# A change to a kernel

A Trainium2 kernel in Tile for eight cores. Each change is traced through the code before it is run; then its result is given, and at the end why.

## The inputs

From the reference program:

~~~python
D_MODEL = 1024
BATCH = 1
SEQ = 512
DEPTH = 2
GRID_W = 64
CTX_LEN = 256
N_MIXERS = 2
EXPAND = 2
D_BRANCH = EXPAND * D_MODEL
FNET_GROUPS = 8
FNET_GROUP_DIM = D_BRANCH // FNET_GROUPS
RET_QK_DIM = 256
RET_HEADS = D_MODEL // RET_QK_DIM
RET_V_DIM = D_BRANCH // RET_HEADS
RET_CHUNK = 128
RET_IN_DIM = 2 * RET_HEADS * RET_QK_DIM + 2 * D_BRANCH
ROPE_BASE = 10000.0
EPS = 1e-6
N_FNET_LAYERS = (DEPTH + 1) // 2
N_RET_LAYERS = DEPTH // 2
kernel_name = 'hybrid_fnet_retention_dit_trunk'
_drawn_inputs = setup_float32
def setup_float32(seed: int = 0) -> dict:
    key = jax.random.key(0)
    ks = jax.random.split(key, 16)
    f32 = jnp.float32
    nrm = lambda k, s: jax.random.normal(k, s, f32)
    return {
        'x': nrm(ks[0], (BATCH, SEQ, D_MODEL)),
        'c': nrm(ks[1], (BATCH, D_MODEL)),
        'ctx': nrm(ks[2], (BATCH, CTX_LEN, D_MODEL)),
        'c_ctx': nrm(ks[3], (D_MODEL,)),
        'norm_g': 1.0 + 0.02 * nrm(ks[4], (DEPTH, D_MODEL)),
        'ada_w': nrm(ks[5], (DEPTH, D_MODEL, 3 * D_MODEL)) * (0.5 * D_MODEL ** -0.5),
        'ada_b': 0.01 * nrm(ks[6], (DEPTH, 3 * D_MODEL)),
        'fnet_w_in': nrm(ks[7], (N_FNET_LAYERS, D_MODEL, 2 * D_BRANCH)) * D_MODEL ** -0.5,
        'fnet_w_out': nrm(ks[8], (N_FNET_LAYERS, D_BRANCH, D_MODEL)) * D_BRANCH ** -0.5,
        'ret_w_in': nrm(ks[9], (N_RET_LAYERS, D_MODEL, RET_IN_DIM)) * D_MODEL ** -0.5,
        'ret_w_out': nrm(ks[10], (N_RET_LAYERS, D_BRANCH, D_MODEL)) * D_BRANCH ** -0.5,
        'ret_decay': (-5.0 - jnp.arange(RET_HEADS, dtype=f32))[None, None, :]
                     + 0.1 * nrm(ks[11], (N_RET_LAYERS, 2, RET_HEADS)),
        'final_g': 1.0 + 0.02 * nrm(ks[12], (D_MODEL,)),
    }
def setup_float32(seed=0):
    import zlib
    import numpy as np
    out = dict(_drawn_inputs(seed))
    spreads = {}
    factors = {'norm_g': 6.865, 'ada_b': 4.977, 'final_g': 2.888}
    for name, (base, spread) in spreads.items():
        noise = np.random.default_rng([zlib.crc32(name.encode()), seed]).standard_normal(out[name].shape)
        drawn = base * np.exp(spread * noise) if base else spread * noise
        out[name] = __import__('jax').numpy.asarray(drawn.astype(out[name].dtype))
    for name, factor in factors.items():
        out[name] = (out[name] * factor).astype(out[name].dtype)
    return out
def setup_inputs():
    return {k: jnp.asarray(v).astype(jnp.bfloat16) for k, v in setup_float32(0).items()}
~~~

## The kernel

This version passes the check below.

~~~python
import numpy as np
import ml_dtypes
from concourse import mybir, bass
BF = mybir.dt.bfloat16
F32 = mybir.dt.float32
AF = mybir.ActivationFunctionType
OP = mybir.AluOpType
AX = mybir.AxisListType
G8 = [list(range(8))]
EPS = 1e-6
L, LC, D = 512, 256, 1024
ALL = ("core_a", "core_b", "hbm")
def input_shard_spec():
    return {
        "x": (None, None, ALL),
        "ctx": (None, None, ALL),
        "c": (None, ALL),
        "c_ctx": (ALL,),
        "ada_w": (None, ALL, None),
        "fnet_w_out": (None, ALL, None),
        "ret_decay": (None, None, ("core_a", "core_b")),
    }
def _rdft(n):
    l = np.arange(n)[:, None].astype(np.float64)
    kc = np.arange(n // 2 + 1)[None, :]
    ks = np.arange(1, n // 2)[None, :]
    return np.concatenate([np.cos(2 * np.pi * l * kc / n), np.sin(2 * np.pi * l * ks / n)], axis=1) / np.sqrt(n)
def _bf(a):
    return np.ascontiguousarray(a).astype(ml_dtypes.bfloat16)
def _consts():
    p = np.arange(128)
    fl = _rdft(L).reshape(4, 128, L).transpose(1, 0, 2)
    fc = _rdft(LC).reshape(2, 128, LC).transpose(1, 0, 2)
    ch = np.arange(256)[:, None].astype(np.float64)
    d = np.arange(256)[None, :]
    cd = np.concatenate([np.cos(2 * np.pi * ch * d / 256), np.sin(2 * np.pi * ch * d / 256)], axis=1) / 16.0
    cd = cd.reshape(2, 128, 512).transpose(1, 0, 2)
    ident = np.eye(128)
    rot = np.zeros((128, 128))
    rot[p[:64] + 64, p[:64]] = -1.0
    rot[p[:64], p[:64] + 64] = 1.0
    quad = (p[:, None] % 32 == p[None, :] % 32).astype(np.float64)
    small = np.concatenate([ident, rot, quad], axis=1)
    f = 10000.0 ** (-(p % 64) / 64.0)
    pos = np.arange(512)
    rope = np.zeros((8, 128, 2, 512))
    for c in range(8):
        ang = (pos // 64 if c % 2 == 0 else pos % 64)[None, :] * f[:, None]
        rope[c, :, 0], rope[c, :, 1] = np.cos(ang), np.sin(ang)
    return _bf(fl), _bf(fc), _bf(cd), _bf(small), _bf(rope)
def kernel(tc, ins, outs):
    nc = tc.nc
    fl_c, fc_c, cd_c, small_c, rope_c = _consts()
    fl_d = nc.inline_tensor(fl_c, name="k_fl")
    fc_d = nc.inline_tensor(fc_c, name="k_fc")
    cd_d = nc.inline_tensor(cd_c, name="k_cd")
    small_d = nc.inline_tensor(small_c, name="k_small")
    rope_d = nc.inline_tensor(rope_c, name="k_rope")
    out = outs[0]
    V, S, PE, G = nc.vector, nc.scalar, nc.tensor, nc.gpsimd
    ld = nc.sync.dma_start
    ET = mybir.EngineType
    order_all = {ET.PE, ET.Activation, ET.DVE, ET.Pool, ET.SP}
    with tc.sbuf_pool(name="sb", bufs=1) as sb, tc.psum_pool(name="ps", bufs=8) as pp, tc.manual_schedule(engines=order_all):
        cnt = [0]
        pairs = (("hl", "qk_all0"), ("adaw0", "Pm"), ("adaw1", "qk_all1"), ("wu0", "h1h0"), ("wz0", "h1h1"), ("fl", "h1c"),
                 ("hc", "kc_all"), ("wo0", "h1p0"), ("osrcc", "osrcb"), ("odst2", "o_all0"), ("odst0", "o_all1"),
                 ("odst1", "h1p1"), ("wi", "t1"), ("Dc2", "qkp"), ("un", "v"), ("xo", "fsrc0"), ("xn", "fsrc1"))
        share = {n: a for a, b in pairs for n in (a, b)}
        def T(shape, dt=BF, name=None):
            cnt[0] += 1
            name = name or f"t{cnt[0]}"
            return sb.tile(shape, dt, name=name, tag=share.get(name, name))
        def PS():
            return pp.tile([128, 512], F32, name="ps", tag="ps")
        def mm(o, lhsT, rhs, start, stop, **kw):
            PE.matmul(o, lhsT=lhsT, rhs=rhs, start=start, stop=stop, **kw)
        def bcast(items):
            with tc.collective(replica_groups=G8, shared_outs=[i[0] for i in items], sems=len(items)) as cc:
                ns = [cc.remote_dma_broadcast_einops(dst, src, remote_sem=sem, **{kind: pat})
                      for sem, (dst, src, kind, pat) in zip(cc.sems, items)]
                for sem, n, it in zip(cc.sems, ns, items):
                    cc.wait_inc(sem, n, acquire=[it[0]])
        AG = ("repeat", "R p f -> S p R f")
        A2A = ("rearrange", "R p S f -> S p R f")
        LNEXP = "natural_log_exp_and_others"
        def evac(eng, out_ap, ps_ap, scale=None, bias=None):
            if eng == "s":
                if scale is None:
                    S.copy(out_ap, ps_ap)
                elif bias is None:
                    S.mul(out_ap, ps_ap, scale)
                else:
                    S.activation(out_ap, ps_ap, AF.Identity, bias=bias, scale=scale)
            else:
                if scale is None:
                    V.tensor_copy(out_ap, ps_ap)
                elif bias is None:
                    V.tensor_scalar_mul(out_ap, ps_ap, scale)
                else:
                    V.tensor_scalar(out_ap, ps_ap, scale, bias, OP.mult, OP.add)
        def warm(n):
            ps = PS()
            for _ in range(n):
                mm(ps[:], ones[:], wsrc[:], True, True)
        def rsqrt(dst, src, scale, shape, nm):
            t = T([128, *shape], F32, "ln" + nm)
            S.activation(t[:], src, AF.Ln, scale=scale, bias=epst[:])
            S.activation(dst, t[:], AF.Exp, scale=-0.5)
        craw = T([128, 2], BF, "craw")
        xo = T([128, 6, 128], BF, "xo")
        adaw = [T([128, 3072], BF, f"adaw{i}") for i in range(2)]
        dec = T([128, 2], BF, "dec")
        ld(out=xo[:, 0:4], in_=ins["x"][0].rearrange("(p t) c -> p t c", t=4))
        ld(out=xo[:, 4:6], in_=ins["ctx"][0].rearrange("(p t) c -> p t c", t=2))
        S.dma_start(out=craw[:, 0:1], in_=ins["c"][0, :].rearrange("(p o) -> p o", o=1))
        ld(out=adaw[0][:], in_=ins["ada_w"][0])
        S.dma_start(out=craw[:, 1:2], in_=ins["c_ctx"][:].rearrange("(p o) -> p o", o=1))
        S.dma_start(out=dec[:], in_=ins["ret_decay"][0, :, :].rearrange("d o -> o d").to_broadcast([128, 2]))
        S.preload_act_table_set("silu_and_others")
        small = T([128, 384], BF, "small")
        ident, rot, quad = small[:, 0:128], small[:, 128:256], small[:, 256:384]
        brow = T([64, 128], BF, "brow")
        ones = T([128, 128], BF, "ones")
        epst = T([128, 1], F32, "epst")
        V.memset(ones[:], 1.0)
        wsrc = T([128, 512], BF, "wsrc")
        V.memset(wsrc[:], 0.0)
        V.memset(epst[:], EPS)
        wi = T([128, 896], mybir.dt.int32, "wi")
        G.iota(wi[:], pattern=[[1, 896]], base=-384, channel_multiplier=-1)
        pid = nc.sync.partition_id()
        pidv = V.partition_id()
        wu0 = T([128, 8, 256], BF, "wu0")
        wz0 = T([128, 8, 256], BF, "wz0")
        fl = T([128, 4, L], BF, "fl")
        fc = T([128, 2, LC], BF, "fc")
        cd = T([128, 2, 512], BF, "cd")
        wo0 = T([128, 2, D], BF, "wo0")
        wf = ins["fnet_w_in"]
        sil = T([128, 2], BF, "sil")
        S.activation(sil[:], craw[:], AF.Silu)
        S.preload_act_table_set(LNEXP)
        ssq = T([128, 6], F32, "ssq")
        ssa = T([128, 8, 6], F32, "ssa")
        junk = T([128, 128], BF, "junk")
        for t in range(6):
            V.scalar_tensor_tensor(junk[:], xo[:, t], 1.0, xo[:, t], OP.mult, OP.mult, accum_out=ssq[:, t : t + 1])
        V.memset(small[0:1, 0:2], 0.0)
        ld(out=small[:], in_=small_d[:, :])
        ld(out=wu0[:], in_=wf[0, :, bass.ds(pid * 256, 256)].rearrange("(k p) c -> p k c", p=128))
        ld(out=brow[0:48, :], in_=ins["ada_b"].rearrange("i (b p) -> (i b) p", p=128))
        ld(out=brow[48:64, :], in_=ins["norm_g"].rearrange("i (b p) -> (i b) p", p=128))
        bcast([(ssa[:], ssq[:], *AG)])
        W = T([128, 896], F32, "W")
        V.tensor_copy(W[:], wi[:])
        def ada_partial(i):
            ps = PS()
            for b in range(24):
                mm(ps[:, 2 * b : 2 * b + 2], adaw[i][:, 128 * b : 128 * b + 128], sil[:], True, True)
            return ps
        def ada_finish(i, red):
            m = T([128, 24, 2], F32, f"mod{i}")
            V.tensor_tensor(m[:], red, bia[:, 24 * i : 24 * i + 24, None].to_broadcast([128, 24, 2]), OP.add)
            V.scalar_tensor_tensor(m[:, 8:16, :], m[:, 8:16, :], 1.0, bia[:, 48 + 8 * i : 56 + 8 * i, None].to_broadcast([128, 8, 2]), OP.add, OP.mult)
            return m
        warm(3)
        psa = ada_partial(0)
        reds = T([128, 6], F32, "reds")
        V.tensor_reduce(reds[:], ssa[:].rearrange("p r f -> p f r"), AX.X, OP.add)
        rs = T([128, 6], F32, "rs")
        rsqrt(rs[:], reds[:], 1.0 / D, [6], "r0")
        xn = T([128, 6, 128], BF, "xn")
        for t in (4, 5, 0, 1, 2, 3):
            if t in (5, 1, 3):
                S.mul(xn[:, t], xo[:, t], rs[:, t : t + 1])
            else:
                V.tensor_scalar_mul(xn[:, t], xo[:, t], rs[:, t : t + 1])
        part0 = T([128, 48], F32, "part0")
        V.tensor_copy(part0[:], psa[:, 0:48])
        all0 = T([128, 8, 48], F32, "all0")
        pnc, pnl = PS(), PS()
        for t in range(2):
            mm(pnc[:, 128 * t : 128 * t + 128], xn[:, 4 + t], ident, True, True)
        for t in range(4):
            mm(pnl[:, 128 * t : 128 * t + 128], xn[:, t], ident, True, True)
        psb = PS()
        mm(psb[:, 0:64], brow[:], ident[0:64, 0:64], True, True)
        psxl, psxc = PS(), PS()
        for t in range(4):
            mm(psxl[:, 128 * t : 128 * t + 128], xo[:, t], ident, True, True)
        for t in range(2):
            mm(psxc[:, 128 * t : 128 * t + 128], xo[:, 4 + t], ident, True, True)
        warm(2)
        hs = T([128, 768], BF, "hs")
        V.tensor_copy(hs[:, 512:768].rearrange("p (q t) -> p q t", t=2), pnc[:, 0:256].rearrange("p (t q) -> p q t", t=2))
        S.copy(hs[:, 0:512].rearrange("p (q t) -> p q t", t=4), pnl[:].rearrange("p (t q) -> p q t", t=4))
        V.memset(wz0[0:1, 0, 0:2], 0.0)
        ld(out=wz0[:], in_=wf[0, :, bass.ds(pid * 256 + 2048, 256)].rearrange("(k p) c -> p k c", p=128))
        hl = T([128, 8, 512], BF, "hl")
        hc = T([128, 8, 256], BF, "hc")
        bcast([(all0[:], part0[:], *AG), (hc[:], hs[:, 512:768], *AG), (hl[:, :, 0:256], hs[:, 0:256], *AG)])
        bia = T([128, 64], F32, "bia")
        V.tensor_copy(bia[:], psb[:, 0:64])
        xsrc = T([128, 8, 96], BF, "xsrc")
        xres = T([128, 8, 96], BF, "xres")
        e2 = T([128, 2], F32, "e2")
        lg = T([128, 2], F32, "lg")
        S.activation(e2[:], dec[:], AF.Exp, scale=float(np.log(2.0)))
        S.activation(lg[:], e2[:], AF.Ln, scale=-1.0, bias=1.0)
        S.copy(xsrc[:, :, 0:32].rearrange("p s (j t) -> p s j t", t=2), psxc[:, 0:256].rearrange("p (t s j) -> p s j t", t=2, s=8))
        for h in range(2):
            v4 = psxl[:].rearrange("p (t h s j) -> p h s j t", t=4, h=2, s=8)[:, h]
            S.copy(xsrc[:, :, 32 + 32 * h : 64 + 32 * h].rearrange("p s (j t) -> p s j t", t=4), v4)
        bcast([(hl[:, :, 256:512], hs[:, 256:512], *AG), (xres[:], xsrc[:], *A2A)])
        red0 = T([128, 48], F32, "red0")
        V.tensor_reduce(red0[:], all0[:].rearrange("p r f -> p f r"), AX.X, OP.add)
        mod0 = ada_finish(0, red0[:].rearrange("p (b c) -> p b c", c=2))
        def modulate(h, c):
            for k in range(8):
                evac("vvs"[k % 3], h[:, k], h[:, k], mod0[:, 8 + k, c : c + 1], mod0[:, k, c : c + 1])
        G.memset(fc[0:1, 0, 0:2], 0.0)
        ld(out=fc[:], in_=fc_d[:, :, :])
        ld(out=cd[:], in_=cd_d[:, :, :])
        ld(out=fl[:], in_=fl_d[:, :, :])
        ld(out=wo0[:], in_=ins["fnet_w_out"][0].rearrange("(t p) c -> p t c", p=128))
        ld(out=adaw[1][:], in_=ins["ada_w"][1])
        wr = ins["ret_w_in"]
        wq1 = T([128, 8, 128], BF, "wq1")
        wk1 = T([128, 8, 128], BF, "wk1")
        wv1 = T([128, 8, 256], BF, "wv1")
        wz1 = T([128, 8, 256], BF, "wz1")
        rope = T([128, 2, 512], BF, "rope")
        ld(out=wk1[:], in_=wr[0, :, bass.ds(pid * 128 + 1024, 128)].rearrange("(k p) c -> p k c", p=128))
        ld(out=wv1[:], in_=wr[0, :, bass.ds(pid * 256 + 2048, 256)].rearrange("(k p) c -> p k c", p=128))
        ld(out=wq1[:], in_=wr[0, :, bass.ds(pid * 128, 128)].rearrange("(k p) c -> p k c", p=128))
        wo1 = T([128, 16, D], BF, "wo1")
        def ld_wo1(*ks):
            for k in ks:
                ld(out=wo1[:, k], in_=ins["ret_w_out"][0, 128 * k : 128 * k + 128, :])
        ld_wo1(0, 1)
        LN16 = float(np.log(16.0))
        b4 = T([128, 4], F32, "b4")
        V.memset(b4[:, 3:4], -LN16)
        Dc = T([128, 2, 640], F32, "Dc")
        Dc2 = T([128, 640], F32, "Dc2")
        t1 = T([128, 896], F32, "t1")
        Dl = T([128, 2, 896], F32, "Dl")
        def tables_a():
            V.tensor_scalar(b4[:, 0:1], lg[:, 0:1], 256.0, -LN16, OP.mult, OP.add)
            V.tensor_scalar(b4[:, 1:2], lg[:, 1:2], 512.0, -LN16, OP.mult, OP.add)
            V.tensor_scalar_mul(b4[:, 2:3], lg[:, 1:2], -1.0)
        def tables_b():
            S.activation(Dc[:, 0], W[:, 256:896], AF.Exp, scale=lg[:, 0:1], bias=b4[:, 0:1])
            S.activation(Dc2[:], W[:, 256:896], AF.Exp, scale=b4[:, 2:3], bias=b4[:, 1:2])
        def tables_c():
            V.tensor_scalar_mul(t1[:], W[:], lg[:, 0:1])
            V.scalar_tensor_tensor(t1[:], W[:], b4[:, 2:3], t1[:], OP.mult, OP.min)
            V.tensor_tensor(Dc[:, 0], Dc[:, 0], Dc2[:], OP.add)
        def tables_d():
            S.activation(Dl[:, 0], t1[:], AF.Exp, bias=b4[:, 3:4])
        def tables_e():
            V.scalar_tensor_tensor(Dl[:, 0, 384:512], ident, 1.0 / 16.0, Dl[:, 0, 384:512], OP.mult, OP.add)
            V.tensor_copy(Dl[:, 1, 0:768], Dl[:, 0, 128:896])
            V.tensor_copy(Dc[:, 1, 0:512], Dc[:, 0, 128:640])
        un = T([128, 6, 256], BF, "un")
        szl = T([128, 2, 512], BF, "szl")
        szc = T([128, 2, 256], BF, "szc")
        def u_pair(h, o, t, e):
            ps = PS()
            for i in range(2):
                for k in range(8):
                    mm(ps[:, 256 * i : 256 * i + 256], h[:, k, o + 128 * i : o + 128 * i + 128], wu0[:, k], k == 0, k == 7)
            evac(e, un[:, t : t + 2].rearrange("p t c -> p (t c)"), ps[:])
        def z_part(h, sz, m, n, between=None):
            ps = PS()
            for k in range(8):
                if k == 4 and between:
                    between()
                mm(ps[:, 0:n], wz0[:, k, 128 * m : 128 * m + 128], h[:, k, :], k == 0, k == 7)
            S.activation(sz[:, m], ps[:, 0:n], AF.Silu)
        def seq_dft(f, t0, nt, n, m, pt, e):
            ps = PS()
            for t in range(nt):
                mm(ps[:, 0:n], un[:, t0 + t, 128 * m : 128 * m + 128], f[:, t], t == 0, t == nt - 1)
            evac(e, pt[:, m], ps[:, 0:n])
        def ch_dft(pt, m, n, sz, gT, late=False):
            h = n // 2
            ps = PS()
            for kk in range(2):
                mm(ps[:, 0 : h + 1], cd[:, kk, 128 * m : 128 * m + 128], pt[:, kk, 0 : h + 1], kk == 0, kk == 1)
            for kk in range(2):
                mm(ps[:, h + 1 : n], cd[:, kk, 256 + 128 * m : 384 + 128 * m], pt[:, kk, h + 1 : n], kk == 0, kk == 1)
            ab = T([128, n], BF, f"ab{n}{m}")
            S.copy(ab[:], ps[:, 0:n])
            y = T([128, n], BF, f"y{n}{m}")
            V.tensor_copy(y[:, 0 : h + 1 : h], ab[:, 0 : h + 1 : h])
            V.tensor_tensor(y[:, 1:h], ab[:, 1:h], ab[:, h + 1 : n], OP.subtract)
            V.tensor_tensor(y[:, h + 1 : n][:, ::-1], ab[:, 1:h], ab[:, h + 1 : n], OP.add)
            gate = lambda: V.tensor_tensor(gT[:, m], y[:], sz[:, m], OP.mult)
            return gate if late else gate()
        def out0(gT, o, c, src, groups=(0, 1)):
            for g in groups:
                cts = range(4 * g, 4 * g + 4)
                pss = [PS() for _ in cts]
                for kk in range(2):
                    for ct, ps in zip(cts, pss):
                        mm(ps[:, 0:256], wo0[:, kk, 128 * ct : 128 * ct + 128], gT[:, kk, o : o + 256], kk == 0, kk == 1)
                for ct, ps in zip(cts, pss):
                    evac("sv"[ct % 2], src[:, :, ct, :], ps[:, 0:256].rearrange("p (s w) -> p s w", s=8), mod0[:, 16 + ct, c : c + 1])
        odst = [T([128, 8, 256], BF, f"odst{i}") for i in range(3)]
        ptl = T([128, 2, 512], BF, "ptl")
        ptc = T([128, 2, 256], BF, "ptc")
        gl = T([128, 2, 512], BF, "gl")
        gc = T([128, 2, 256], BF, "gc")
        flat2 = lambda s: s[:].rearrange("p s c w -> p s (c w)")
        modulate(hc, 1)
        u_pair(hc, 0, 4, "v")
        tables_a()
        modulate(hl[:, :, 0:256], 0)
        tables_b()
        modulate(hl[:, :, 256:512], 0)
        S.preload_act_table_set("silu_and_others")
        z_part(hc, szc, 0, 256)
        z_part(hc, szc, 1, 256)
        u_pair(hl, 0, 0, "v")
        u_pair(hl, 256, 2, "v")
        for m in range(2):
            seq_dft(fc, 4, 2, 256, m, ptc, "sv"[m])
        tables_c()
        z_part(hl, szl, 0, 512)
        for m in range(2):
            ch_dft(ptc, m, 256, szc, gc)
        for m in range(2):
            seq_dft(fl, 0, 4, 512, m, ptl, "sv"[m])
        srcc = T([128, 8, 8, 32], BF, "osrcc")
        out0(gc, 0, 1, srcc)
        ps1 = ada_partial(1)
        part1 = T([128, 48], F32, "part1")
        V.tensor_copy(part1[:], ps1[:, 0:48])
        all1 = T([128, 8, 48], F32, "all1")
        bcast([(odst[2][:], flat2(srcc), *A2A), (all1[:], part1[:], *AG)])
        ch_dft(ptl, 0, 512, szl, gl)
        fin1 = ch_dft(ptl, 1, 512, szl, gl, late=True)
        z_part(hl, szl, 1, 512)
        S.preload_act_table_set(LNEXP)
        red1 = T([128, 48], F32, "red1")
        V.tensor_reduce(red1[:], all1[:].rearrange("p r f -> p f r"), AX.X, OP.add)
        mod1 = ada_finish(1, red1[:].rearrange("p (b c) -> p b c", c=2))
        gk = T([128, 8, 32], BF, "gk")
        V.tensor_copy(gk[:], mod1[:, 16:24, 0:1].to_broadcast([128, 8, 32]))
        fin1()
        h1c = T([128, 8, 8, 32], BF, "h1c")
        h1h = [T([128, 8, 8, 32], BF, f"h1h{i}") for i in range(2)]
        h1p = [T([128, 8, 256], BF, f"h1p{i}") for i in range(3)]
        x1r = [T([128, 256], F32, f"x1r{i}") for i in range(2)]
        def x1_sum(i):
            xo_ = 0 if i == 2 else 32 + 32 * i
            ps = PS()
            mm(ps[:, 0:256].rearrange("p (k w) -> p k w", k=8), ident, xres[:, :, xo_ : xo_ + 32], True, False)
            for r in range(8):
                mm(ps[:, 0:256], ident, odst[i][:, r, :], False, r == 7)
            sq = T([128, 256], BF, f"sq1_{i}")
            S.activation(sq[:], ps[:, 0:256], AF.Square)
            return ps, sq
        def x1_scale(i, ps):
            c = 1 if i == 2 else 0
            xs = T([128, 8, 32], F32, f"xs{i}")
            V.tensor_tensor(xs[:], ps[:, 0:256].rearrange("p (k w) -> p k w", k=8), mod1[:, 8:16, c : c + 1].to_broadcast([128, 8, 32]), OP.mult)
            return xs
        def h1_scale(i, sq):
            ps2 = PS()
            for k in range(8):
                mm(ps2[:, 0:32], ones[:], sq[:, 32 * k : 32 * k + 32], k == 0, k == 7)
            rb = T([128, 32], F32, f"rb{i}")
            rsqrt(rb[:], ps2[:, 0:32], 1.0 / D, [32], f"r1{i}")
            return rb
        def h1_make(i, xs, rb):
            c = 1 if i == 2 else 0
            h1 = T([128, 8, 32], BF, f"h1_{i}")
            V.tensor_tensor(xs[:], xs[:], rb[:, None, :].to_broadcast([128, 8, 32]), OP.mult)
            V.tensor_tensor(h1[:], xs[:], mod1[:, 0:8, c : c + 1].to_broadcast([128, 8, 32]), OP.add)
            return h1
        G.memset(wz1[0:1, 0, 0:2], 0.0)
        ld(out=wz1[:], in_=wr[0, :, bass.ds(pid * 256 + 4096, 256)].rearrange("(k p) c -> p k c", p=128))
        ld(out=rope[:], in_=rope_d[bass.ds(pid, 1), :, :, :].rearrange("o p s n -> (o p) s n"))
        fg = T([128, 256], BF, "fg")
        for q in range(4):
            ld(out=fg[32 * q : 32 * q + 32, :], in_=ins["final_g"][256 * q : 256 * q + 256].rearrange("(o c) -> o c", o=1).to_broadcast([32, 256]))
        ld_wo1(2, 3, 4)
        flat = lambda a: a[:].rearrange("p r k w -> p r (k w)")
        srcA = T([128, 8, 8, 32], BF, "osrca")
        srcB = T([128, 8, 8, 32], BF, "osrcb")
        psx, sqx = x1_sum(2)
        out0(gl, 0, 0, srcA, (0,))
        rbx = h1_scale(2, sqx)
        out0(gl, 0, 0, srcA, (1,))
        h1 = h1_make(2, x1_scale(2, psx), rbx)
        out0(gl, 256, 0, srcB)
        bcast([(odst[0][:], flat2(srcA), *A2A), (flat(h1c), h1[:].rearrange("p k w -> p (k w)"), *AG), (odst[1][:], flat2(srcB), *A2A)])
        kc = T([128, 256], BF, "kc")
        kc_all = T([128, 8, 256], BF, "kc_all")
        v = T([128, 6, 256], BF, "v")
        def repack(i, src):
            V.tensor_copy(h1p[i][:].rearrange("p k (r w) -> p k r w", r=8), src[:].rearrange("p r k w -> p k r w"))
        def v_pair(i, t, between=None):
            ps = PS()
            for a in range(2):
                for k in range(8):
                    if between and (a, k) == (0, 4):
                        between()
                    mm(ps[:, 256 * a : 256 * a + 256], h1p[i][:, k, 128 * a : 128 * a + 128], wv1[:, k], k == 0, k == 7)
            evac("s", v[:, t : t + 2].rearrange("p t c -> p (t c)"), ps[:])
        gtr = T([128, 256], F32, "gtr")
        psg = PS()
        for k in range(8):
            q = k // 2
            mm(psg[32 * q : 32 * q + 32, 128 * (k % 2) : 128 * (k % 2) + 128], gk[:, k], ident, True, True, tile_position=(0, 32 * q))
        S.copy(gtr[:], psg[:, 0:256])
        X0 = x1_sum(0)
        xs0 = x1_scale(0, X0[0])
        repack(2, h1c)
        pskc = PS()
        rb0 = h1_scale(0, X0[1])
        h10 = h1_make(0, xs0, rb0)
        for k in range(8):
            mm(pskc[:, 0:256], wk1[:, k], h1c[:, :, k, :], k == 0, k == 7)
        evac("s", kc[:], pskc[:, 0:256])
        tables_d()
        X1 = x1_sum(1)
        xs1 = x1_scale(1, X1[0])
        rb1 = []
        v_pair(2, 4, between=lambda: rb1.append(h1_scale(1, X1[1])))
        h11 = h1_make(1, xs1, rb1[0])
        V.memset(wo1[0:1, 5, 0:2], 0.0)
        ld_wo1(5, 6, 7, 8)
        S.preload_act_table_set("silu_and_others")
        AGh = [(flat(h1h[i]), h[:].rearrange("p k w -> p (k w)"), *AG) for i, h in ((0, h10), (1, h11))]
        bcast([AGh[0], (kc_all[:], kc[:], *AG), AGh[1]])
        xb = [T([128, 8, 32], BF, f"xb{i}") for i in range(2)]
        for b, X in zip(xb, (X0, X1)):
            V.tensor_copy(b[:], X[0][:, 0:256].rearrange("p (k w) -> p k w", k=8))
        def x1_rows(i):
            psr = PS()
            for k in range(8):
                q = k // 2
                mm(psr[32 * q : 32 * q + 32, 128 * (k % 2) : 128 * (k % 2) + 128], xb[i][:, k], ident, True, True, tile_position=(0, 32 * q))
            V.tensor_copy(x1r[i][:], psr[:, 0:256])
        qk = T([128, 2, 2, 256], BF, "qk")
        qk_all = [T([128, 8, 512], BF, f"qk_all{i}") for i in range(2)]
        sz1 = T([128, 2, 512], BF, "sz1")
        def proj(w_, i):
            ps = PS()
            for k in range(8):
                mm(ps[:, 0:256], w_[:, k], h1h[i][:, :, k, :], k == 0, k == 7)
            qc = T([128, 256], BF)
            qs = T([128, 256], BF)
            V.tensor_tensor(qc[:], ps[:, 0:256], rope[:, 0, 256 * i : 256 * i + 256], OP.mult)
            V.tensor_tensor(qs[:], ps[:, 0:256], rope[:, 1, 256 * i : 256 * i + 256], OP.mult)
            return qc, qs
        def rope_mm(p, o):
            ps = PS()
            mm(ps[:, 0:256], ident, p[0][:], True, False)
            mm(ps[:, 0:256], rot, p[1][:], False, True)
            S.copy(o, ps[:, 0:256])
        def z1_part(i):
            ps = PS()
            for m in range(2):
                for k in range(8):
                    mm(ps[:, 256 * m : 256 * m + 256], wz1[:, k, 128 * m : 128 * m + 128], h1h[i][:, :, k, :], k == 0, k == 7)
            S.activation(sz1[:, :, 256 * i : 256 * i + 256], ps[:].rearrange("p (m n) -> p m n", m=2), AF.Silu)
        flatq = lambda i: (qk_all[i][:], qk[:, i].rearrange("p a n -> p (a n)"), *AG)
        peer = (pidv // 2) * 2 + ((pidv + 1) % 2)
        qkp = T([128, 2, 2, 256], BF, "qkp")
        kcp = T([128, 256], BF, "kcp")
        pk0 = proj(wk1, 0)
        pq0 = proj(wq1, 0)
        rope_mm(pk0, qk[:, 0, 1])
        pk1 = proj(wk1, 1)
        rope_mm(pq0, qk[:, 0, 0])
        pq1 = proj(wq1, 1)
        rope_mm(pk1, qk[:, 1, 1])
        repack(0, h1h[0])
        repack(1, h1h[1])
        z1_part(0)
        rope_mm(pq1, qk[:, 1, 0])
        bcast([flatq(0), flatq(1)])
        G.memset(wo1[0:1, 9, 0:2], 0.0)
        ld_wo1(*range(9, 16))
        v_pair(0, 0)
        tables_e()
        for i in range(2):
            x1_rows(i)
        V.tensor_copy(kcp[:], kc_all[:, bass.ds(peer, 1), :].rearrange("p o f -> p (o f)"))
        V.tensor_copy(qkp[:, 0].rearrange("p a n -> p (a n)"), qk_all[0][:, bass.ds(peer, 1), :].rearrange("p o f -> p (o f)"))
        z1_part(1)
        V.tensor_copy(qkp[:, 1].rearrange("p a n -> p (a n)"), qk_all[1][:, bass.ds(peer, 1), :].rearrange("p o f -> p (o f)"))
        Pm = T([128, 6, 512], BF, "Pm")
        def scores(i, t):
            ps = PS()
            for s_ in range(2):
                tt = t + 1 - s_
                for j, (a, ac) in enumerate(((qk, kc), (qkp, kcp))):
                    key = ac[:, 128 * (tt - 4) : 128 * (tt - 3)] if t >= 4 else a[:, tt // 2, 1, 128 * (tt % 2) : 128 * (tt % 2) + 128]
                    mm(ps[:, 256 * s_ : 256 * s_ + 256], key, a[:, i, 0], j == 0, j == 1)
            o = (256 - 128 * t if t < 4 else 0) + 256 * i
            V.tensor_tensor(Pm[:, t : t + 2, 256 * i : 256 * i + 256], ps[:].rearrange("p (s n) -> p s n", s=2), (Dl if t < 4 else Dc)[:, :, o : o + 256], OP.mult)
        fsrc = [T([128, 8, 96], BF, f"fsrc{i}") for i in range(2)]
        fdst = [T([128, 8, 96], BF, f"fdst{i}") for i in range(2)]
        order = (4, 5, 0, 1, 2, 3)
        slot = (1, 0, 3, 2, 5, 4)
        def pv(i, between=None):
            sqs = []
            for m in range(2):
                ps = PS()
                for j, t in enumerate(order):
                    mm(ps[:, 0:256], v[:, t, 128 * m : 128 * m + 128], Pm[:, slot[t], 256 * i : 256 * i + 256], j == 0, j == 5)
                sq = T([128, 256], BF, f"sqv{i}{m}")
                S.activation(sq[:], ps[:, 0:256], AF.Square)
                sqs.append(sq)
                if m == 1 and between:
                    between()
                V.tensor_tensor(fsrc[i][:, :, 32 * m : 32 * m + 32], ps[:, 0:256].rearrange("p (s w) -> p s w", s=8), sz1[:, m, 256 * i : 256 * i + 256].rearrange("p (s w) -> p s w", s=8), OP.mult)
            return sqs
        def head_ss(i, sqs):
            ps = PS()
            for m in range(2):
                mm(ps[:, 0:256], ones[:], sqs[m][:], m == 0, m == 1)
            (V.tensor_copy if i else S.copy)(fsrc[i][:, :, 64:96], ps[:, 0:256].rearrange("p (s w) -> p s w", s=8))
        hrs = []
        def head_sum(i):
            fd = fdst[i][:].rearrange("p (h a) f -> p h a f", a=2)
            hr = T([128, 4, 32], F32, f"hr{i}")
            V.tensor_tensor(hr[:], fd[:, :, 0, 64:96], fd[:, :, 1, 64:96], OP.add)
            hrs.append(hr)
        def head_rs(i):
            hrb = T([128, 4, 32], BF, f"hrb{i}")
            rsqrt(hrb[:], hrs[i][:], 1.0 / 512, [4, 32], f"h{i}")
            hrs[i] = hrb
        def head_gate(i):
            fd = fdst[i][:].rearrange("p (h a) f -> p h a f", a=2)
            gs = T([128, 4, 4, 32], BF, f"gs{i}")
            for a in range(2):
                V.tensor_tensor(gs[:, :, 2 * a : 2 * a + 2, :], fd[:, :, a, 0:64].rearrange("p h (m w) -> p h m w", m=2), hrs[i][:, :, None, :].to_broadcast([128, 4, 2, 32]), OP.mult)
            return gs
        quadf = T([128, 128], F32, "quadf")
        V.tensor_copy(quadf[:], quad)
        for t in (4, 0, 2):
            scores(0, t)
        v_pair(1, 2)
        S.preload_act_table_set(LNEXP)
        scores(1, 4)
        s0 = pv(0)
        scores(1, 0)
        head_ss(0, s0)
        bcast([(fdst[0][:], fsrc[0][:], *A2A)])
        scores(1, 2)
        s1 = pv(1, between=lambda: head_sum(0))
        head_rs(0)
        head_ss(1, s1)
        g0 = head_gate(0)
        warm(2)
        bcast([(fdst[1][:], fsrc[1][:], *A2A)])
        o_all = [T([128, 8, 256], BF, f"o_all{i}") for i in range(2)]
        ks = [4 * h + 2 * a + m for a in range(2) for h in range(4) for m in range(2)]
        def out1(gs, pso, lo, hi):
            for k in ks[lo:hi]:
                for q in range(4):
                    mm(pso[32 * q : 32 * q + 32, 0:256], gs[:, k // 4, k % 4, :], wo1[:, k, 256 * q : 256 * q + 256], k == ks[0], k == ks[15], tile_position=(0, 32 * q), skip_group_check=True)
        def final_a(i, pso):
            x2 = T([128, 256], F32, f"x2{i}")
            V.tensor_tensor(x2[:], pso[:, 0:256], gtr[:], OP.mult)
            V.tensor_tensor(x2[:], x2[:], x1r[i][:], OP.add)
            fsq = T([128, 1], F32, f"fsq{i}")
            jk = T([128, 256], BF, f"jk{i}")
            S.activation(jk[:], x2[:], AF.Square, accum_out=fsq[:])
            return x2, fsq
        def final_b(i, x2, fsq):
            ps = PS()
            mm(ps[:, 0:1], quadf[:], fsq[:], True, True)
            fr = T([128, 1], F32, f"fr{i}")
            rsqrt(fr[:], ps[:, 0:1], 1.0 / D, [1], f"f{i}")
            o_sb = T([128, 256], BF, f"o_sb{i}")
            V.scalar_tensor_tensor(o_sb[:], x2[:], fr[:], fg[:], OP.mult, OP.mult)
            return o_sb
        def store(i):
            for q in range(4):
                (nc.sync if q % 2 == 0 else nc.scalar).dma_start(
                    out=out[0, 256 * i : 256 * i + 256, 256 * q : 256 * q + 256].rearrange("(r t) c -> t r c", t=32),
                    in_=o_all[i][32 * q : 32 * q + 32],
                )
        p0, p1 = PS(), PS()
        out1(g0, p0, 0, 16)
        head_sum(1)
        head_rs(1)
        g1 = head_gate(1)
        f0 = final_a(0, p0)
        out1(g1, p1, 0, 12)
        o0 = final_b(0, *f0)
        bcast([(o_all[0][:], o0[:], *AG)])
        out1(g1, p1, 12, 16)
        f1 = final_a(1, p1)
        o1 = final_b(1, *f1)
        bcast([(o_all[1][64 * h : 64 * h + 64], o1[64 * h : 64 * h + 64, :], *AG) for h in range(2)])
        store(0)
        store(1)
~~~

## The check

Each version is built for the chip and then run in the instruction-level simulator with its race detector on. The run must end, and the outputs must be finite and agree with the reference within bounds. A version can fail by a data race, a semaphore race, a deadlock, NaN or inf, wrong values, a read of memory that it has not written, or a refusal by the build. The simulator fills memory that was never written with NaN and refuses most reads of bytes that still belong to an earlier tile. Tile gives a tile its slot at its first write; tiles of one tag take their slots in the order in which the code first writes them, while other ready work may be reordered; a deadlock over slots is found when the kernel is built. The race detector takes semaphore waits and drains, with what follows from them, as order. Queue order serves between TensorE's matmuls and transposes, except in the row-tile case below; on another engine it does not order a compute instruction's write after an earlier compute instruction's read, whatever the distance. It also counts as data races, when nothing orders them, two engines on one PSUM bank and 32-partition quadrant, reads included; two matmuls from different row tiles of one tiling mode into one bank and quadrant; and two Pool instructions in which different Q7 cores both read or both write the same 16 partitions, the cores being counted from each operand's start partition. A wait on an engine's compute instruction covers its earlier compute instructions. Most reads of SBUF or PSUM bytes last written under another tensor's name are refused, padding included.

## Change 1, to the kernel above

~~~diff
--- before.py
+++ after.py
@@ -13,7 +13,6 @@
 def input_shard_spec():
     return {
         "x": (None, None, ALL),
-        "ctx": (None, None, ALL),
         "c": (None, ALL),
         "c_ctx": (ALL,),
         "ada_w": (None, ALL, None),
@@ -35,12 +34,11 @@
     d = np.arange(256)[None, :]
     cd = np.concatenate([np.cos(2 * np.pi * ch * d / 256), np.sin(2 * np.pi * ch * d / 256)], axis=1) / 16.0
     cd = cd.reshape(2, 128, 512).transpose(1, 0, 2)
-    ident = np.eye(128)
     rot = np.zeros((128, 128))
     rot[p[:64] + 64, p[:64]] = -1.0
     rot[p[:64], p[:64] + 64] = 1.0
     quad = (p[:, None] % 32 == p[None, :] % 32).astype(np.float64)
-    small = np.concatenate([ident, rot, quad], axis=1)
+    small = np.concatenate([rot, quad], axis=1)
     f = 10000.0 ** (-(p % 64) / 64.0)
     pos = np.arange(512)
     rope = np.zeros((8, 128, 2, 512))
@@ -63,7 +61,7 @@
     order_all = {ET.PE, ET.Activation, ET.DVE, ET.Pool, ET.SP}
     with tc.sbuf_pool(name="sb", bufs=1) as sb, tc.psum_pool(name="ps", bufs=8) as pp, tc.manual_schedule(engines=order_all):
         cnt = [0]
-        pairs = (("hl", "qk_all0"), ("adaw0", "Pm"), ("adaw1", "qk_all1"), ("wu0", "h1h0"), ("wz0", "h1h1"), ("fl", "h1c"),
+        pairs = (("hl", "qk_all0"), ("adaw0a", "Pm"), ("adaw0b", "wq1"), ("cx", "wv1"), ("adaw1", "qk_all1"), ("wu0", "h1h0"), ("wz0", "h1h1"), ("fl", "h1c"),
                  ("hc", "kc_all"), ("wo0", "h1p0"), ("osrcc", "osrcb"), ("odst2", "o_all0"), ("odst0", "o_all1"),
                  ("odst1", "h1p1"), ("wi", "t1"), ("Dc2", "qkp"), ("un", "v"), ("xo", "fsrc0"), ("xn", "fsrc1"))
         share = {n: a for a, b in pairs for n in (a, b)}
@@ -108,19 +106,32 @@
             S.activation(t[:], src, AF.Ln, scale=scale, bias=epst[:])
             S.activation(dst, t[:], AF.Exp, scale=-0.5)
         craw = T([128, 2], BF, "craw")
-        xo = T([128, 6, 128], BF, "xo")
-        adaw = [T([128, 3072], BF, f"adaw{i}") for i in range(2)]
+        xo = T([128, 4, 128], BF, "xo")
+        cx = T([128, 2, 1024], BF, "cx")
+        adaw0a = T([128, 2048], BF, "adaw0a")
+        adaw0b = T([128, 1024], BF, "adaw0b")
+        adaw1 = T([128, 3072], BF, "adaw1")
         dec = T([128, 2], BF, "dec")
-        ld(out=xo[:, 0:4], in_=ins["x"][0].rearrange("(p t) c -> p t c", t=4))
-        ld(out=xo[:, 4:6], in_=ins["ctx"][0].rearrange("(p t) c -> p t c", t=2))
+        wu0 = T([128, 8, 256], BF, "wu0")
+        wz0 = T([128, 8, 256], BF, "wz0")
+        brow = T([64, 128], BF, "brow")
+        wf = ins["fnet_w_in"]
+        wu_src = lambda k: wf[0, 128 * k : 128 * k + 512, bass.ds(pid * 256, 256)].rearrange("(k p) c -> p k c", p=128)
+        ld(out=xo[:], in_=ins["x"][0].rearrange("(p t) c -> p t c", t=4))
         S.dma_start(out=craw[:, 0:1], in_=ins["c"][0, :].rearrange("(p o) -> p o", o=1))
-        ld(out=adaw[0][:], in_=ins["ada_w"][0])
+        ld(out=adaw0a[:], in_=ins["ada_w"][0, :, 0:2048])
         S.dma_start(out=craw[:, 1:2], in_=ins["c_ctx"][:].rearrange("(p o) -> p o", o=1))
+        for t in range(2):
+            ld(out=cx[:, t], in_=ins["ctx"][0, 128 * t : 128 * t + 128, :])
         S.dma_start(out=dec[:], in_=ins["ret_decay"][0, :, :].rearrange("d o -> o d").to_broadcast([128, 2]))
         S.preload_act_table_set("silu_and_others")
-        small = T([128, 384], BF, "small")
-        ident, rot, quad = small[:, 0:128], small[:, 128:256], small[:, 256:384]
-        brow = T([64, 128], BF, "brow")
+        small = T([128, 256], BF, "small")
+        rot, quad = small[:, 0:128], small[:, 128:256]
+        pid = nc.sync.partition_id()
+        pidv = V.partition_id()
+        ld(out=wu0[:, 0:4], in_=wu_src(0))
+        S.dma_start(out=brow[0:48, :], in_=ins["ada_b"].rearrange("i (b p) -> (i b) p", p=128))
+        S.dma_start(out=brow[48:64, :], in_=ins["norm_g"].rearrange("i (b p) -> (i b) p", p=128))
         ones = T([128, 128], BF, "ones")
         epst = T([128, 1], F32, "epst")
         V.memset(ones[:], 1.0)
@@ -129,102 +140,120 @@
         V.memset(epst[:], EPS)
         wi = T([128, 896], mybir.dt.int32, "wi")
         G.iota(wi[:], pattern=[[1, 896]], base=-384, channel_multiplier=-1)
-        pid = nc.sync.partition_id()
-        pidv = V.partition_id()
-        wu0 = T([128, 8, 256], BF, "wu0")
-        wz0 = T([128, 8, 256], BF, "wz0")
+        ident = T([128, 128], BF, "ident")
         fl = T([128, 4, L], BF, "fl")
         fc = T([128, 2, LC], BF, "fc")
         cd = T([128, 2, 512], BF, "cd")
         wo0 = T([128, 2, D], BF, "wo0")
-        wf = ins["fnet_w_in"]
+        W = T([128, 896], F32, "W")
+        V.tensor_copy(W[:], wi[:])
+        V.tensor_scalar(ident[:], W[:, 384:512], 0.0, None, OP.is_equal)
+        ident = ident[:]
         sil = T([128, 2], BF, "sil")
         S.activation(sil[:], craw[:], AF.Silu)
         S.preload_act_table_set(LNEXP)
-        ssq = T([128, 6], F32, "ssq")
-        ssa = T([128, 8, 6], F32, "ssa")
-        junk = T([128, 128], BF, "junk")
-        for t in range(6):
-            V.scalar_tensor_tensor(junk[:], xo[:, t], 1.0, xo[:, t], OP.mult, OP.mult, accum_out=ssq[:, t : t + 1])
-        V.memset(small[0:1, 0:2], 0.0)
-        ld(out=small[:], in_=small_d[:, :])
-        ld(out=wu0[:], in_=wf[0, :, bass.ds(pid * 256, 256)].rearrange("(k p) c -> p k c", p=128))
-        ld(out=brow[0:48, :], in_=ins["ada_b"].rearrange("i (b p) -> (i b) p", p=128))
-        ld(out=brow[48:64, :], in_=ins["norm_g"].rearrange("i (b p) -> (i b) p", p=128))
-        bcast([(ssa[:], ssq[:], *AG)])
-        W = T([128, 896], F32, "W")
-        V.tensor_copy(W[:], wi[:])
-        def ada_partial(i):
-            ps = PS()
-            for b in range(24):
-                mm(ps[:, 2 * b : 2 * b + 2], adaw[i][:, 128 * b : 128 * b + 128], sil[:], True, True)
-            return ps
-        def ada_finish(i, red):
-            m = T([128, 24, 2], F32, f"mod{i}")
-            V.tensor_tensor(m[:], red, bia[:, 24 * i : 24 * i + 24, None].to_broadcast([128, 24, 2]), OP.add)
-            V.scalar_tensor_tensor(m[:, 8:16, :], m[:, 8:16, :], 1.0, bia[:, 48 + 8 * i : 56 + 8 * i, None].to_broadcast([128, 8, 2]), OP.add, OP.mult)
+        ssq = T([128, 4], F32, "ssq")
+        ssa = T([128, 8, 4], F32, "ssa")
+        junk = T([128, 512], BF, "junk")
+        junk2 = T([128, 512], BF, "junk2")
+        for t in range(4):
+            V.scalar_tensor_tensor(junk[:, 0:128], xo[:, t], 1.0, xo[:, t], OP.mult, OP.mult, accum_out=ssq[:, t : t + 1])
+        def ada_partial(ps, w_, b0, n):
+            for b in range(n):
+                mm(ps[:, 2 * (b0 + b) : 2 * (b0 + b) + 2], w_[:, 128 * b : 128 * b + 128], sil[:], True, True)
+        def ada_finish(i, red, lo=0, hi=24, m=None):
+            m = m or T([128, 24, 2], F32, f"mod{i}")
+            V.tensor_tensor(m[:, lo:hi], red, bia[:, 24 * i + lo : 24 * i + hi, None].to_broadcast([128, hi - lo, 2]), OP.add)
+            if lo == 0:
+                V.scalar_tensor_tensor(m[:, 8:16, :], m[:, 8:16, :], 1.0, bia[:, 48 + 8 * i : 56 + 8 * i, None].to_broadcast([128, 8, 2]), OP.add, OP.mult)
             return m
+        warm(5)
+        psa = PS()
+        ada_partial(psa, adaw0a, 0, 16)
+        psb = PS()
+        mm(psb[:, 0:64], brow[:], ident[0:64, 0:64], True, True)
+        part0 = T([128, 32], F32, "part0")
+        all0 = T([128, 8, 32], F32, "all0")
+        sc2 = T([128, 2, 2], F32, "sc2")
+        bia = T([128, 64], F32, "bia")
+        reds = T([128, 4], F32, "reds")
+        rs = T([128, 4], F32, "rs")
+        rc = T([128, 2], F32, "rc")
+        S.copy(part0[:], psa[:, 0:32])
+        V.scalar_tensor_tensor(junk[:], cx[:, 0, 0:512], 1.0, cx[:, 0, 0:512], OP.mult, OP.mult, accum_out=sc2[:, 0, 0:1])
+        V.memset(wu0[0:1, 4, 0:2], 0.0)
+        ld(out=wu0[:, 4:8], in_=wu_src(4))
+        S.activation(junk2[:], cx[:, 0, 512:1024], AF.Square, accum_out=sc2[:, 1, 0:1])
+        V.tensor_copy(bia[:], psb[:, 0:64])
+        V.scalar_tensor_tensor(junk[:], cx[:, 1, 0:512], 1.0, cx[:, 1, 0:512], OP.mult, OP.mult, accum_out=sc2[:, 0, 1:2])
+        S.activation(junk2[:], cx[:, 1, 512:1024], AF.Square, accum_out=sc2[:, 1, 1:2])
+        V.tensor_reduce(reds[:], ssa[:].rearrange("p r f -> p f r"), AX.X, OP.add)
+        V.tensor_tensor(sc2[:, 0], sc2[:, 0], sc2[:, 1], OP.add)
+        bcast([(ssa[:], ssq[:], *AG), (all0[:], part0[:], *AG)])
+        rsqrt(rs[:], reds[:], 1.0 / D, [4], "r0")
+        rsqrt(rc[:], sc2[:, 0], 1.0 / D, [2], "rc")
+        V.memset(wz0[0:1, 0, 0:2], 0.0)
+        ld(out=wz0[:], in_=wf[0, :, bass.ds(pid * 256 + 2048, 256)].rearrange("(k p) c -> p k c", p=128))
+        red0 = T([128, 32], F32, "red0")
+        V.tensor_reduce(red0[:], all0[:].rearrange("p r f -> p f r"), AX.X, OP.add)
+        mod0 = ada_finish(0, red0[:].rearrange("p (b c) -> p b c", c=2), 0, 16)
+        dg = T([128, 2, 128], BF, "dg")
+        for t in range(2):
+            V.tensor_scalar_mul(dg[:, t], ident, rc[:, t : t + 1])
+        xn = T([128, 4, 128], BF, "xn")
+        for t in range(4):
+            G.tensor_scalar_mul(xn[:, t], xo[:, t], rs[:, t : t + 1])
+        hl = T([128, 8, 512], BF, "hl")
+        hc = T([128, 8, 256], BF, "hc")
+        hs = T([128, 512], BF, "hs")
+        un = T([128, 6, 256], BF, "un")
         warm(3)
-        psa = ada_partial(0)
-        reds = T([128, 6], F32, "reds")
-        V.tensor_reduce(reds[:], ssa[:].rearrange("p r f -> p f r"), AX.X, OP.add)
-        rs = T([128, 6], F32, "rs")
-        rsqrt(rs[:], reds[:], 1.0 / D, [6], "r0")
-        xn = T([128, 6, 128], BF, "xn")
-        for t in (4, 5, 0, 1, 2, 3):
-            if t in (5, 1, 3):
-                S.mul(xn[:, t], xo[:, t], rs[:, t : t + 1])
-            else:
-                V.tensor_scalar_mul(xn[:, t], xo[:, t], rs[:, t : t + 1])
-        part0 = T([128, 48], F32, "part0")
-        V.tensor_copy(part0[:], psa[:, 0:48])
-        all0 = T([128, 8, 48], F32, "all0")
-        pnc, pnl = PS(), PS()
-        for t in range(2):
-            mm(pnc[:, 128 * t : 128 * t + 128], xn[:, 4 + t], ident, True, True)
+        pst = [PS() for _ in range(4)]
+        for k in range(8):
+            p = pst[2 * (k // 4) + k % 2][:, 256 * (k // 2 % 2) : 256 * (k // 2 % 2) + 256]
+            for t in range(2):
+                mm(p[:, 128 * t : 128 * t + 128], cx[:, t, 128 * k : 128 * k + 128], dg[:, t], True, True)
+            evac("vs"[k % 2], hc[:, k], p, mod0[:, 8 + k, 1:2], mod0[:, k, 1:2])
+        pnl = PS()
         for t in range(4):
             mm(pnl[:, 128 * t : 128 * t + 128], xn[:, t], ident, True, True)
-        psb = PS()
-        mm(psb[:, 0:64], brow[:], ident[0:64, 0:64], True, True)
-        psxl, psxc = PS(), PS()
-        for t in range(4):
-            mm(psxl[:, 128 * t : 128 * t + 128], xo[:, t], ident, True, True)
-        for t in range(2):
-            mm(psxc[:, 128 * t : 128 * t + 128], xo[:, 4 + t], ident, True, True)
-        warm(2)
-        hs = T([128, 768], BF, "hs")
-        V.tensor_copy(hs[:, 512:768].rearrange("p (q t) -> p q t", t=2), pnc[:, 0:256].rearrange("p (t q) -> p q t", t=2))
-        S.copy(hs[:, 0:512].rearrange("p (q t) -> p q t", t=4), pnl[:].rearrange("p (t q) -> p q t", t=4))
-        V.memset(wz0[0:1, 0, 0:2], 0.0)
-        ld(out=wz0[:], in_=wf[0, :, bass.ds(pid * 256 + 2048, 256)].rearrange("(k p) c -> p k c", p=128))
-        hl = T([128, 8, 512], BF, "hl")
-        hc = T([128, 8, 256], BF, "hc")
-        bcast([(all0[:], part0[:], *AG), (hc[:], hs[:, 512:768], *AG), (hl[:, :, 0:256], hs[:, 0:256], *AG)])
-        bia = T([128, 64], F32, "bia")
-        V.tensor_copy(bia[:], psb[:, 0:64])
-        xsrc = T([128, 8, 96], BF, "xsrc")
-        xres = T([128, 8, 96], BF, "xres")
+        hv = lambda h: (hs[:, 256 * h : 256 * h + 256].rearrange("p (q t) -> p q t", t=4), pnl[:].rearrange("p (t q) -> p q t", t=4)[:, 64 * h : 64 * h + 64])
+        V.tensor_copy(*hv(0))
+        S.copy(*hv(1))
+        bcast([(hl[:, :, 0:256], hs[:, 0:256], *AG), (hl[:, :, 256:512], hs[:, 256:512], *AG)])
+        psu = [PS(), PS()]
+        for k in range(8):
+            for i in range(2):
+                mm(psu[i][:, 0:256], hc[:, k, 128 * i : 128 * i + 128], wu0[:, k], k == 0, k == 7)
+        V.tensor_copy(un[:, 4], psu[0][:, 0:256])
+        S.copy(un[:, 5], psu[1][:, 0:256])
         e2 = T([128, 2], F32, "e2")
         lg = T([128, 2], F32, "lg")
         S.activation(e2[:], dec[:], AF.Exp, scale=float(np.log(2.0)))
         S.activation(lg[:], e2[:], AF.Ln, scale=-1.0, bias=1.0)
-        S.copy(xsrc[:, :, 0:32].rearrange("p s (j t) -> p s j t", t=2), psxc[:, 0:256].rearrange("p (t s j) -> p s j t", t=2, s=8))
-        for h in range(2):
-            v4 = psxl[:].rearrange("p (t h s j) -> p h s j t", t=4, h=2, s=8)[:, h]
-            S.copy(xsrc[:, :, 32 + 32 * h : 64 + 32 * h].rearrange("p s (j t) -> p s j t", t=4), v4)
-        bcast([(hl[:, :, 256:512], hs[:, 256:512], *AG), (xres[:], xsrc[:], *A2A)])
-        red0 = T([128, 48], F32, "red0")
-        V.tensor_reduce(red0[:], all0[:].rearrange("p r f -> p f r"), AX.X, OP.add)
-        mod0 = ada_finish(0, red0[:].rearrange("p (b c) -> p b c", c=2))
+        V.memset(adaw0b[0:1, 0:2], 0.0)
+        ld(out=adaw0b[:], in_=ins["ada_w"][0, :, 2048:3072])
+        xsrc = T([128, 8, 64], BF, "xsrc")
+        xres = T([128, 8, 64], BF, "xres")
+        def raw_x():
+            psxl = PS()
+            for t in range(4):
+                mm(psxl[:, 128 * t : 128 * t + 128], xo[:, t], ident, True, True)
+            for h in range(2):
+                v4 = psxl[:].rearrange("p (t h s j) -> p h s j t", t=4, h=2, s=8)[:, h]
+                S.copy(xsrc[:, :, 32 * h : 32 + 32 * h].rearrange("p s (j t) -> p s j t", t=4), v4)
         def modulate(h, c):
             for k in range(8):
                 evac("vvs"[k % 3], h[:, k], h[:, k], mod0[:, 8 + k, c : c + 1], mod0[:, k, c : c + 1])
         G.memset(fc[0:1, 0, 0:2], 0.0)
         ld(out=fc[:], in_=fc_d[:, :, :])
+        ld(out=small[:], in_=small_d[:, :])
         ld(out=cd[:], in_=cd_d[:, :, :])
         ld(out=fl[:], in_=fl_d[:, :, :])
         ld(out=wo0[:], in_=ins["fnet_w_out"][0].rearrange("(t p) c -> p t c", p=128))
-        ld(out=adaw[1][:], in_=ins["ada_w"][1])
+        cown = T([32, 1024], BF, "cown")
+        ld(out=cown[:], in_=ins["ctx"][0, bass.ds(pid * 32, 32), :])
+        ld(out=adaw1[:], in_=ins["ada_w"][1])
         wr = ins["ret_w_in"]
         wq1 = T([128, 8, 128], BF, "wq1")
         wk1 = T([128, 8, 128], BF, "wk1")
@@ -263,7 +292,6 @@
             V.scalar_tensor_tensor(Dl[:, 0, 384:512], ident, 1.0 / 16.0, Dl[:, 0, 384:512], OP.mult, OP.add)
             V.tensor_copy(Dl[:, 1, 0:768], Dl[:, 0, 128:896])
             V.tensor_copy(Dc[:, 1, 0:512], Dc[:, 0, 128:640])
-        un = T([128, 6, 256], BF, "un")
         szl = T([128, 2, 512], BF, "szl")
         szc = T([128, 2, 256], BF, "szc")
         def u_pair(h, o, t, e):
@@ -314,8 +342,6 @@
         gl = T([128, 2, 512], BF, "gl")
         gc = T([128, 2, 256], BF, "gc")
         flat2 = lambda s: s[:].rearrange("p s c w -> p s (c w)")
-        modulate(hc, 1)
-        u_pair(hc, 0, 4, "v")
         tables_a()
         modulate(hl[:, :, 0:256], 0)
         tables_b()
@@ -323,6 +349,13 @@
         S.preload_act_table_set("silu_and_others")
         z_part(hc, szc, 0, 256)
         z_part(hc, szc, 1, 256)
+        raw_x()
+        psg0 = PS()
+        ada_partial(psg0, adaw0b, 0, 8)
+        part0g = T([128, 16], F32, "part0g")
+        all0g = T([128, 8, 16], F32, "all0g")
+        S.copy(part0g[:], psg0[:, 0:16])
+        bcast([(all0g[:], part0g[:], *AG), (xres[:], xsrc[:], *A2A)])
         u_pair(hl, 0, 0, "v")
         u_pair(hl, 256, 2, "v")
         for m in range(2):
@@ -334,8 +367,12 @@
         for m in range(2):
             seq_dft(fl, 0, 4, 512, m, ptl, "sv"[m])
         srcc = T([128, 8, 8, 32], BF, "osrcc")
+        red0g = T([128, 16], F32, "red0g")
+        V.tensor_reduce(red0g[:], all0g[:].rearrange("p r f -> p f r"), AX.X, OP.add)
+        ada_finish(0, red0g[:].rearrange("p (b c) -> p b c", c=2), 16, 24, mod0)
         out0(gc, 0, 1, srcc)
-        ps1 = ada_partial(1)
+        ps1 = PS()
+        ada_partial(ps1, adaw1, 0, 24)
         part1 = T([128, 48], F32, "part1")
         V.tensor_copy(part1[:], ps1[:, 0:48])
         all1 = T([128, 8, 48], F32, "all1")
@@ -355,11 +392,14 @@
         h1p = [T([128, 8, 256], BF, f"h1p{i}") for i in range(3)]
         x1r = [T([128, 256], F32, f"x1r{i}") for i in range(2)]
         def x1_sum(i):
-            xo_ = 0 if i == 2 else 32 + 32 * i
-            ps = PS()
-            mm(ps[:, 0:256].rearrange("p (k w) -> p k w", k=8), ident, xres[:, :, xo_ : xo_ + 32], True, False)
+            ps = PS()
+            if i == 2:
+                for k in range(8):
+                    mm(ps[:, 32 * k : 32 * k + 32], cown[:, 128 * k : 128 * k + 128], ident[0:32, 0:32], True, False, skip_group_check=True)
+            else:
+                mm(ps[:, 0:256].rearrange("p (k w) -> p k w", k=8), ident, xres[:, :, 32 * i : 32 * i + 32], True, False)
             for r in range(8):
-                mm(ps[:, 0:256], ident, odst[i][:, r, :], False, r == 7)
+                mm(ps[:, 0:256], ident, odst[i][:, r, :], False, r == 7, skip_group_check=i == 2)
             sq = T([128, 256], BF, f"sq1_{i}")
             S.activation(sq[:], ps[:, 0:256], AF.Square)
             return ps, sq
~~~

### Trace

1. Hunks in order.
   - `input_shard_spec` loses "ctx", so each core holds all 256 rows by 1024.
   - `small` shrinks to rot and quad. `ident` is built from `W`.
   - Tags: adaw0a/Pm, adaw0b/wq1, cx/wv1.
   - Loads: `xo` has 4 slots, `cx` is [128,2,1024], the ada weights are split, `wu0` comes in two halves, `brow` goes through the ScalarE queue.
   - The statistics block is rewritten: `ssq`, `ssa`, `sc2`, `part0`, `all0`, `reds`, and one merged `bcast` for `ssa` and `all0`.
   - `hc` is now made locally from `cx` and `dg`. `hl` goes in one broadcast of two items.
   - `adaw0b`, `part0g` and `all0g` carry the gate columns late. `xres` is now 64 wide.
   - `cown` is [32,1024]. `x1_sum(2)` takes its residual from `cown` by eight matmuls.

2. Tags. `cx` is 2·1024·2 = 4096 bytes per partition, and `wv1` is 8·256·2 = 4096. `adaw0b` is 2048 bytes and so is `wq1`. `adaw0a` is 4096, while `Pm` is 6·512·2 = 6144. Could `wq1` get its slot ahead of `adaw0b`? The memset of `adaw0b` is written in the code before `ld(out=wq1[:]...)`, but the readers of `adaw0b` come later, in `ada_partial(psg0, adaw0b, 0, 8)`. The sync queue then holds wk1, wv1, wq1 and `ld_wo1(0, 1)`, and the wq1 load waits for PE. The loads that PE needs before that point (fc, fl, cd, wo0, cown, adaw1) sit earlier on the queue. The wv1 load waits for the `cx` readers, which need `mod0`, the second half of `wu0` and the first broadcast; all of these are earlier too. No cycle appears.

3. `ident`. W = j − 384 − p at column j, so columns 384 to 511 give j' − p, and `OP.is_equal` with 0.0 gives 1 on the diagonal. The values are small integers, exact in fp32. The write precedes `ident[0:64, 0:64]` and all later uses. The name `ident` is rebound to an AP, which the closures accept. The load of `small` comes before `quadf` and `rope_mm`, so rot and quad are written in time.

4. `wu0`. `wu_src(0)` covers rows 0 to 511 as k 0..3, and `wu_src(4)` covers rows 512 to 1023. `pid` is assigned before the first call of the lambda. The memset touches `wu0[0:1, 4, 0:2]`, and the second load overwrites it. This closes.

5. The statistics block. Who writes `ssa` before it is read? The tile is created by `ssa = T([128, 8, 4], F32, "ssa")`, which writes nothing. The lines after it fill `ssq[:, t : t + 1]` for t = 0..3. Then come, in this order:
   `V.tensor_reduce(reds[:], ssa[:].rearrange("p r f -> p f r"), AX.X, OP.add)`
   `V.tensor_tensor(sc2[:, 0], sc2[:, 0], sc2[:, 1], OP.add)`
   `bcast([(ssa[:], ssq[:], *AG), (all0[:], part0[:], *AG)])`
   The only writer of `ssa` is the collective, through `shared_outs=[i[0] for i in items]` and `acquire=[it[0]]`, and it is traced after the reduce.

6. Does anything still make the reduce wait for that broadcast? Dependencies follow the order in which instructions are traced. A read before the write yields at most a write-after-read edge: the broadcast into `ssa` would wait for the reduce, never the reverse. The engines are under `tc.manual_schedule(engines=order_all)`, with DVE in the set. In the old code `bcast([(ssa[:], ssq[:], *AG)])` stood well above the reduce; that line is removed and its replacement stands below. "ssa" is not in `pairs`, so its tag has only this tile, and no other tensor of that name has written its bytes. At the reduce all 8·4 words per partition are unwritten, and the tile has not yet had the first write that gives it a slot. The read of `ssa` is therefore a read of memory without a writer. If it did execute, it would take NaN into `reds`, then `rs`, `xn` and `hl`.

7. Others in the block. `all0` is reduced after the `bcast`. `sc2[:, 1, ...]` comes from the two Square activations and `sc2[:, 0, ...]` from the two vector ops, all before the add. `bia` is copied from `psb` before `ada_finish`. For `mod0`, columns 0..15 are written first, and 16..23 come from `red0g` before `out0`, the first reader of `16 + ct`.

8. `hc` from `cx`. `pst[2 * (k // 4) + k % 2]`: k=0 gives tile 0 columns 0..255 (VectorE), k=1 tile 1 (ScalarE), k=2 tile 0 columns 256..511, k=4 tile 2, k=7 tile 3 columns 256..511. Each bank has one evacuating engine. The later matmul into tile 0 is against the VectorE read of the same bank; bank-level dependencies within a tile order them. `start=True` on every matmul clears bits only, and nothing accumulates here.

9. `pnl` is read by VectorE (`hv(0)`) and ScalarE (`hv(1)`) on one bank. Two engines on one bank could collide; Tile serializes same-bank pairs of engines within a tensor. This closes. `G.tensor_scalar_mul` on `xn` has SBUF operands only, which GpSimd may use.

10. `x1_sum(2)`. Eight matmuls write `ps[:, 32 * k : 32 * k + 32]`, each with `True, False`. Then nine-way summing goes on with `mm(ps[:, 0:256], ident, odst[i][:, r, :], False, ...)`. What do the written-bits hold? By the PSUM page of the Trainium skill, a starting matmul clears the bits of the whole 2 KiB bank in its quadrants, data kept. k=0 sets columns 0..31; k=1 clears those and sets 32..63; k=4 leaves only 128..159; k=7 leaves only 224..255. At r=0 without start, columns 0..223 have clear bits and are overwritten; columns 224..255 accumulate. The context residual is lost for seven of eight blocks. `skip_group_check=True` hides nothing but the check. Those values go through `h1c` into keys and values, so the outputs would differ. This is a second fault, of wrong values.

11. `xres` indices: `xsrc` is [.,8,64], and `x1_sum` reads `32 * i : 32 * i + 32` for i = 0, 1, inside 64. `xo` at 4·128·2 bytes is 1024 against `fsrc0` 8·96·2 = 1536; the tag takes the larger. `xo` is read by `raw_x` long before fsrc0 is written.

12. Weighing. The overwritten residual of step 10 can show only at the comparison of outputs. The reduce of `ssa` in step 5 is met earlier and on every schedule, since no edge can put the later-traced broadcast ahead of it. The expected first failure is the read of the never-written `ssa`; NaN spreading from it is the next candidate, and wrong values come behind.

Verdict before the run: it reads memory that it has not written, or goes out of bounds (chance of passing: 2 in 100).

### Result

The version read memory that it had not written, or went out of bounds.

~~~text
concourse.bass_interp.WorkerFailure: Worker process crashed during simulation: 1 (exit code 1), 2 (exit code 1), 3 (exit code 1), 4 (exit code 1), 5 (exit code 1), 6 (exit code 1), 7 (exit code 1), 8 (exit code 1)
Worker 1 raised RuntimeError: Attempt to read data for sbuf tensor ssa_148 (id: 29) accessed memory that's uninitialized
(The other workers' errors are in this exception's `raised`, and on stderr.)
~~~

## Trying a fix

Step 5 found it: `ssa_148` is the tile `ssa`, reduced into `reds` above the `bcast` that alone writes it. The reduce has to follow that line. Step 10's separate fault is mended too: only `k == 0` may start the `cown` matmuls.

~~~diff
--- before.py
+++ after.py
@@ -188,7 +188,7 @@
         V.scalar_tensor_tensor(junk[:], cx[:, 1, 0:512], 1.0, cx[:, 1, 0:512], OP.mult, OP.mult, accum_out=sc2[:, 0, 1:2])
         S.activation(junk2[:], cx[:, 1, 512:1024], AF.Square, accum_out=sc2[:, 1, 1:2])
-        V.tensor_reduce(reds[:], ssa[:].rearrange("p r f -> p f r"), AX.X, OP.add)
         V.tensor_tensor(sc2[:, 0], sc2[:, 0], sc2[:, 1], OP.add)
         bcast([(ssa[:], ssq[:], *AG), (all0[:], part0[:], *AG)])
+        V.tensor_reduce(reds[:], ssa[:].rearrange("p r f -> p f r"), AX.X, OP.add)
         rsqrt(rs[:], reds[:], 1.0 / D, [4], "r0")
         rsqrt(rc[:], sc2[:, 0], 1.0 / D, [2], "rc")
@@ -396,5 +396,5 @@
             if i == 2:
                 for k in range(8):
-                    mm(ps[:, 32 * k : 32 * k + 32], cown[:, 128 * k : 128 * k + 128], ident[0:32, 0:32], True, False, skip_group_check=True)
+                    mm(ps[:, 32 * k : 32 * k + 32], cown[:, 128 * k : 128 * k + 128], ident[0:32, 0:32], k == 0, False, skip_group_check=True)
             else:
                 mm(ps[:, 0:256].rearrange("p (k w) -> p k w", k=8), ident, xres[:, :, 32 * i : 32 * i + 32], True, False)
~~~

The acquired `ssa` makes the moved reduce wait for all eight senders, and neither broadcast source needs `reds`, so no cycle arises. One start clears the bank; seven later blocks overwrite clear columns, and the nine-way sum keeps all eight residual blocks. No space is added. The main risks are the 32-row matmuls beside 128-row ones in one bank, and the bf16 rounding of `dg`; a pass is likelier than not. Chance of passing: 80 in 100.

The patched version passed the check.

The pass confirms that `ssa` is now written before it is reduced, and that the 32-row `cown` matmuls and the rounding of `dg` stay within the check; nothing was run on a chip. The move cures the read and gives up no part of the change. Placing the broadcast right after `S.copy(part0[:], psa[:, 0:32])` would serve too. The `k == 0` hunk is not proven, since no run tested it alone.

## Why change 1 failed

What decides the case is a rule settled for eight cores: `wait_inc`, as called here, executes nothing by itself, and of this core's accesses to the buffers in `acquire=[it[0]]` only the later ones wait for the count. A reduce written above the collective gets no wait from it.

In the kernel before the change, `bcast([(ssa[:], ssq[:], *AG)])` stood above the reduce and gave it that wait.

A chip would be harmed too: the code leaves the reduce with no wait for the peers' sums, so `rs`, `xn` and `hl` would come from leftover SBUF bytes. That was not run.

The trace in hindsight. The forecast of the failure was right. Steps 5 and 6 decided it.

Step 2 is false in "which need `mod0`, the second half of `wu0`": the `cx` readers use no `wu0`. Its k = 4..7 half is first read by the `psu` matmuls, written after the `cx` matmuls. `mod0` is needed by some of them: the matmuls of k = 2, 3, 6 and 7 write banks that the evacuations of k = 0, 1, 4 and 5 read first, and those evacuations take `mod0`. Step 2 is also false in "The loads that PE needs before that point (fc, fl, cd, wo0, cown, adaw1)": PE first uses all six after `ada_partial(psg0, adaw0b, 0, 8)`, though they do sit earlier on the queue.

Step 10 reads the PSUM rule rightly: each starting matmul clears its whole bank's bits, so on a chip columns 0..223 would lose the context residual. Its "so the outputs would differ" is not shown as a failure of the check. The failing run stopped earlier, and the patched version starts only at `k == 0`, so neither run tells whether the old lines would have left the outputs outside the bounds.

To carry over. When a collective is merged with another or moved, check for each destination that every read meant to take its data is still written after the collective, because the acquire guards only later accesses.
